# A change to a kernel

A Trainium2 kernel in raw Bass. Each change is traced through the code before it is run; then its result is given, and at the end why.

## The inputs

From the reference program:

~~~python
D_MODEL = 1024
BATCH = 1
SEQ = 512
DEPTH = 1
DEC_BATCH = 8
DEC_SEQ = 8
PAST_LEN = 4096
PAGE_SIZE = 128
N_BRANCH = 4
BR_WIDTH = D_MODEL // 2
SGU_GROUPS = 4
SGU_CHUNK = 128
SGU_GDIM = BR_WIDTH // SGU_GROUPS
LRU_HEADS = 4
LRU_HDIM = BR_WIDTH // LRU_HEADS
CONV_W = 4
LRU_C = 8.0
POOL_WINDOWS = (2, 4, 8, 16)
POOL_GROUPS = len(POOL_WINDOWS)
POOL_GDIM = BR_WIDTH // POOL_GROUPS
POOL_BUF = max(POOL_WINDOWS) - 1
HG_HEADS = 4
HG_DK = BR_WIDTH // HG_HEADS
HG_DV = BR_WIDTH // HG_HEADS
HG_CHUNK = 64
N_MEM = 256
X_HEADS = 4
X_HDIM = D_MODEL // X_HEADS
N_EXPERTS = 16
N_GROUPS = 4
EXPERTS_PER_GROUP = N_EXPERTS // N_GROUPS
TOP_K = 2
D_EXPERT = D_MODEL // 2
DN_ALPHA = (2 * DEPTH) ** 0.25
DN_BETA = (8 * DEPTH) ** -0.25
LN_EPS = 1e-5
RMS_EPS = 1e-6
SPLIT_POINTS = tuple(BR_WIDTH * k for k in range(1, 10))
IN_WIDTH = 9 * BR_WIDTH + N_BRANCH * D_MODEL
kernel_name = 'hybrid_gated_sgu_rglru_pool_hgrn2_moe_step'
~~~

The reference program's inputs, by name, type and shape:

~~~text
x_prompt: float32 [1, 512, 1024]
x_sample: float32 [8, 8, 1024]
mem_prompt: float32 [1, 256, 1024]
cache_mem_k: float32 [1, 8, 256, 4, 256]
cache_mem_v: float32 [1, 8, 256, 4, 256]
state_conv: float32 [1, 8, 3, 512]
state_rglru: float32 [1, 8, 512]
state_pool: float32 [1, 8, 15, 512]
state_hgrn: float32 [1, 8, 4, 128, 128]
ln_in_g: float32 [1024]
ln_in_b: float32 [1024]
w_in: float32 [1, 1024, 8704]
b_in: float32 [1, 8704]
sgu_ln_g: float32 [1, 512]
sgu_ln_b: float32 [1, 512]
sgu_w: float32 [1, 4, 128, 128]
sgu_b: float32 [1, 4, 128]
conv_w: float32 [1, 4, 512]
conv_b: float32 [1, 512]
lru_wr: float32 [1, 4, 128, 128]
lru_br: float32 [1, 512]
lru_wi: float32 [1, 4, 128, 128]
lru_bi: float32 [1, 512]
lru_lambda: float32 [1, 512]
pool_w: float32 [1, 4, 128, 128]
pool_b: float32 [1, 512]
pool_scale: float32 [1, 512]
hgrn_lb: float32 [1, 512]
hgrn_norm_g: float32 [1, 128]
w_branch: float32 [1, 4, 512, 1024]
w_out: float32 [1, 1024, 1024]
x_wq: float32 [1, 1024, 1024]
x_wk: float32 [1, 1024, 1024]
x_wv: float32 [1, 1024, 1024]
x_wo: float32 [1, 1024, 1024]
ln_g: float32 [1, 3, 1024]
ln_b: float32 [1, 3, 1024]
router_w: float32 [1024, 16]
router_b: float32 [16]
e_wg: float32 [1, 16, 1024, 512]
e_wu: float32 [1, 16, 1024, 512]
e_wd: float32 [1, 16, 512, 1024]
~~~

## The kernel

This version passes the check below. Parts that the changes do not touch are left out, as marked.

~~~python
from contextlib import ExitStack
import numpy as np
import concourse.bass as bass
from concourse import mybir
F32 = mybir.dt.float32
I32 = mybir.dt.int32
ALU = mybir.AluOpType
ACT = mybir.ActivationFunctionType
AX = mybir.AxisListType.X
D = 1024
W = 512
TP = 512
NSEQ, LSEQ = 8, 8
TS = NSEQ * LSEQ
T = TP + TS
P = 128
KD = D // P
KW = W // P
TILES = [P] * (TP // P) + [TS]
NT = len(TILES)
HALF = T // 2
PP = HALF * 2 - TP
PH = HALF - PP
NMEM, XH, XD = 256, 4, 256
NE, NG, EPG, DE = 16, 4, 4, 512
ALPHA = 2.0 ** 0.25
LN_EPS, RMS_EPS = 1e-5, 1e-6
CONV_W, POOL_BUF = 4, 15
# ... lines 29 to 36 left out
GU, GV, GY, GX, GC, GQ, GF, GI, GO, GZ = range(10)
# ... lines 38 to 41 left out
PAR_NG = PAR_PS + 4
PAR_N = PAR_NG + 1
C_ID, C_ONE, C_TRI, C_STRI, C_MASK = 0, 128, 256, 384, 512
# ... lines 45 to 48 left out
C_N = C_RC + 4 * 16
# ... lines 50 to 72 left out
def psum_schedule():
    uses, count = {}, [0] * 8
    def add(name, bank):
        uses[name] = (bank, count[bank])
        count[bank] += 1
    turn = {"low": 0, "high": 0}
    def low(name):
        add(name, turn["low"] % 4)
        turn["low"] += 1
# ... lines 82 to 94 stand in the diff
            merge_base = merge_base or list(count)
# ... lines 96 to 102 stand in the diff
    for t in range(NT):
        low(f"mix{t}a")
        low(f"mix{t}b")
        high(f"yT{t}a")
        high(f"yT{t}b")
# ... lines 108 to 135 left out
    return uses, merge_base, moe_base
def z_units():
    out = [("go", h) for h in range(KW)] + [(g, j) for j in range(KW) for g in ("xb", "c")]
    out += [(g, j) for j in range(KW) for g in ("yg", "u")] + [("v", t) for t in range(NT)]
# ... lines 140 to 147 stand in the diff
    total = sum(weight.get(step[1], 1) for step in own)
    count, done = len(rest), 0
    for step in own:
        steps.append(step)
# ... lines 152 to 156 left out
        for _ in range(count):
# ... lines 158 to 183 left out
    for j in range(KW):
        steps.append(("sgu", "product", j))
        merge(1)
        steps.append(("sgu", "out", j))
# ... lines 188 to 194 stand in the diff
        what, h = step[1], step[2]
        if what == "keys":
            return [f"kdT{h}", f"kdS{h}"]
        if what == "state":
            return [f"U{h}", f"US{h}a", f"US{h}b"]
        if what == "diag":
            return [f"L{h}d", f"M{h}d"]
        if what.startswith("lev"):
            n = int(what[3:]) - 1
            if 0 <= n < len(LEVELS):
                return [f"L{h}{n}"] + ([f"M{h}{n}"] if LEVELS[n] <= 4 else [])
            return []
        if what == "out":
            return [f"OP{h}", f"OS{h}"]
        if what == "norm":
            return [f"SP{h}", f"SS{h}"]
        return []
    if step[0] == "states":
        return ["oc", "op", "oq"]
    if step[1] != "product":
# ... lines 215 to 227 stand in the diff
    plan += [(f"wq{c}", 1, f"q{c}3") for c in range(4)]
    plan += [(f"wx{c}", 1, f"att{NT - 1}{'ab'[c // 2]}") for c in range(4)]
    landed, out = [0] * RING, []
    for n, (name, dmas, last) in enumerate(plan):
# ... lines 232 to 236 left out
def trunk(nc, x_p, x_s, mem, ck, cv, st_conv, st_h, st_pool, st_hg, ln_in_g, ln_in_b, w_in, b_in, sgu_g, sgu_b_ln,
# ... lines 238 to 240 left out
    uses, merge_base, moe_base = psum_schedule()
    steps = mixer_steps()
    chunks, first_merge, landed_all = weight_plan()
# ... lines 244 to 248 left out
    with ExitStack() as ctx:
        base = 16512
        def place(name, at, shape, dtype=F32):
            size = int(np.prod(shape[1:]))
            assert base + 4 * (at + size) <= 229344, name
            return nc.alloc_sbuf_tensor_at(name, shape, dtype, offset=base + 4 * at, align_bytes=4)
        def sem(name):
            return ctx.enter_context(nc.semaphore(name))
        ring = place("ring", 0, [P, RING, SLOT])
        xT = place("xT", 12288, [P, KD, T])
# ... lines 259 to 264 left out
        lng = place("lng", 35840, [P, D])
        lnb = place("lnb", 36864, [P, D])
        s_old = place("s_old", 35840, [P, NSEQ, P])
        s_new = place("s_new", 36864, [P, NSEQ, P])
        cst = place("cst", 37888, [P, C_N])
        pc = place("pc", 40520, [P, 120])
# ... lines 271 to 273 left out
        swT = place("swT", 42176, [P, KW, P])
        sbT = place("sbT", 42688, [P, KW, TS])
        x_tok = place("x_tok", 42944, [P, NT, D])
# ... lines 277 to 282 left out
        xpad = place("xpad", 48704, [P, KW, 3 + TP + NSEQ * (3 + LSEQ)])
# ... lines 284 to 286 left out
        pst = place("pst", 52652, [P, KW, NSEQ * POOL_BUF])
        h0 = place("h0", 53132, [P, KW, NSEQ])
        mem_tok = place("mem_tok", 16896, [P, 2, D])
        memT = place("memT", 18944, [P, KD, NMEM])
        par = place("par", 20992, [P, P])
        raw_pool = place("raw_pool", 21120, [P, W])
        raw_conv = place("raw_conv", 21632, [P, W])
# ... lines 294 to 301 stand in the diff
        csum = place("csum", 42944 + 1422, [P, 2, POOL_BUF + TP + NSEQ * (POOL_BUF + LSEQ)])
        sgu_rows = place("sgu_rows", 51116, [P, W])
        sg_g = place("sg_g", 35840, [P, W])
        sg_b = place("sg_b", 36352, [P, W])
        gate = place("gate", 33280, [P, 2, HALF])
# ... lines 307 to 342 left out
        bank = [ctx.enter_context(nc.psum_tensor(f"bank{b}", [P, 512], F32)) for b in range(8)]
        full = [sem(f"bank{b}_full") for b in range(8)]
        free = [sem(f"bank{b}_free") for b in range(8)]
        passed = sem("loop_wait_passed")
        landed = [sem(f"ring{k}_landed") for k in range(RING)]
        def acquire(eng, name):
            b, n = uses[name]
            if n:
                eng.wait_ge(free[b], n)
            return bank[b], full[b]
        def loop_wait(eng, semaphore, value):
            eng.wait_ge(semaphore, value)
            eng.sem_inc(passed, 1)
        def plain_wait(eng, semaphore, value):
            eng.wait_ge(semaphore, value)
        def tiles_used(eng):
            eng.wait_ge(rt_eid, 1)
# ... lines 360 to 365 left out
        def arrived(eng, name):
            b, n = uses[name]
            eng.wait_ge(full[b], n + 1)
            return bank[b], free[b]
# ... lines 370 to 379 stand in the diff
        hg_vm, hg_sub, hg_exp, hg_x, hg_att, hg_rs, hg_done = (
            sem("hgrn_values_masked"), sem("hgrn_level_log"), sem("hgrn_level_decay"), sem("hgrn_level_scaled"),
            sem("hgrn_scores"), sem("hgrn_rms"), sem("hgrn_head_done"))
        hg_snew, hg_stored = sem("hgrn_states_new"), sem("hgrn_states_stored")
        pl_pad, pl_d = sem("pool_padded"), sem("pool_differences")
        lr_c0, lr_y, lr_u, lr_l = sem("lru_abs"), sem("lru_exp"), sem("lru_one_plus"), sem("lru_ln")
        lr_xc, lr_a, lr_m, lr_s, lr_done = (sem("lru_conv"), sem("lru_decay"), sem("lru_square"), sem("lru_root"),
                                            sem("lru_head_done"))
        v_normed, st_cols, sgu_done = sem("spatial_values_normed"), sem("state_columns"), sem("sgu_done")
        mer_add = sem("merge_added")
        b_in_rows = b_in.rearrange("a (c p) -> (a c) p", p=P)
        win = w_in.rearrange("a (k p) n -> p (a k) n", p=P)
        def w1024(w, c):
            return w[0].rearrange("(k p) n -> p k n", p=P)[:, :, 256 * c:256 * c + 256]
        def slot_k8(k):
            return ring[:, k, :].rearrange("p (k n) -> p k n", k=KD)
# ... lines 396 to 399 left out
        table_rest = sem("table_past_tiles_zeroed")
        k_landed, v_landed = ([sem(f"memory_{x}{n}_landed") for n in range(2)] for x in ("keys", "values"))
        att_max, att_prob = sem("scores_max"), sem("probabilities")
        x2_stored, rt_landed, rt_logit, rt_chosen, rt_slots, rt_eid = (
            sem("x2_stored"), sem("router_inputs_landed"), sem("router_scores"), sem("experts_chosen"),
            sem("slots_written"), sem("tile_experts"))
        hot_ready, xg_idx, xg_landed = sem("slot_table_one_hots"), sem("gather_index"), [sem("rows0_gathered"), sem("rows1_gathered")]
        ys_stored, yab_landed = [sem("expert_rows0_stored"), sem("expert_rows1_stored")], [sem("pair0_gathered"), sem("pair1_gathered")]
        landed_hi = [sem(f"ring{k}_landed") for k in range(RING, 2 * RING)]
        mlanded = landed + landed_hi
        combined = sem("expert_rows_combined")
        rows_filled = sem("unused_tiles_filled")
        PAR_LOADS, RAW_LOADS, SMALL_LOADS = 9, 4 + NSEQ, 3
# ... lines 413 to 419 stand in the diff
                    if last is None:
                        i, k = divmod(n - RING - first_merge, 6)
                        u = MERGE_LAST[k]
                        b = 2 + u % 2
                        sp.wait_ge(full[b], merge_base[b] + 8 * i + u // 2 + 1)
                    else:
                        b, use = uses[last]
                        sp.wait_ge(full[b], use + 1)
            def load(n, parts):
# ... lines 429 to 462 stand in the diff
                if k % 3 == 0:
                    src = w_branch[0, bass.ds(br, 1), :, (k // 3) * 512:(k // 3) * 512 + 512]
                    return slot_k4(s), src.rearrange("a (k p) n -> p (a k) n", p=P)
                c = (k // 3) * 2 + k % 3 - 1
                return slot_k8(s), win[:, :, bass.ds(GZ * W + br * D + 256 * c, 256)]
# ... lines 468 to 471 left out
            with sp.Fori(PEEL + 1, 4) as i:
                for k in range(6):
                    u = MERGE_LAST[k]
                    b = 2 + u % 2
                    loop_wait(sp, full[b], i * 8 + (merge_base[b] - 8 + u // 2 + 1))
                    dst, src = merge_parts(3 - i, k)
                    sp.dma_start(dst, src).then_inc(landed[(first_merge + k) % RING], 16)
# ... lines 479 to 493 left out
            for u in range(2):
# ... lines 495 to 497 left out
                for k in range(6):
# ... lines 499 to 501 left out
                    dst, src = expert_parts(e, u, k)
                    sp.dma_start(dst, src).then_inc(mlanded[6 * u + k], 16)
            used = tiles_used(sp)
            with sp.Fori(1, MOE_T // 2) as i:
                for u in range(2):
                    with sp.If(i * 2 + u < used):
                        e = sp.value_load(eid[0:1, bass.ds(i * 2 + u, 1)], min_val=0, max_val=NE - 1)
                        for k in range(6):
                            b = chunk_bank[k]
                            loop_wait(sp, full[b], i * 2 + (moe_base[b] + u - 1))
                            dst, src = expert_parts(e, u, k)
                            sp.dma_start(dst, src).then_inc(mlanded[6 * u + k], 16)
        @block.scalar
        def _(act):
# ... lines 516 to 520 left out
            def copy_out(name, dst, cols, rows=P):
                ps, fr = arrived(act, name)
                act.activation(dst, ps[0:rows, cols[0]:cols[1]] if len(dst.shape) == 2 else
# ... lines 524 to 561 stand in the diff
                b = pc[:, col:col + 1]
                fn = {"yg": ACT.Gelu_apprx_tanh, "q": ACT.Silu, "go": ACT.Silu}.get(g, ACT.Identity)
                at = half * HALF
                if g == "xb":
                    if half == 0:
                        act.activation(xpad[:, j, 3:3 + HALF], ps[:, 0:HALF], fn, bias=b).then_inc(fr, 1)
                    else:
                        act.activation(xpad[:, j, 3 + HALF:3 + TP], ps[:, 0:PH], fn, bias=b)
# ... lines 570 to 578 stand in the diff
                        act.wait_ge(hg_done, h)
                    else:
                        act.wait_ge(x0_stored, 16 * NT)
                    f = f_all[:, h]
                    for half in range(2):
# ... lines 584 to 606 left out
                elif what == "norm":
                    for name, a, b in ((f"SP{h}", 0, TP), (f"SS{h}", TP, T)):
                        ps, fr = arrived(act, name)
                        act.activation(tmp[:, 4, a:b], ps[:, 0:b - a], ACT.Ln, bias=small[:, 32:33],
                                       scale=1.0 / P).then_inc(fr, 1)
# ... lines 612 to 620 stand in the diff
                    act.activation(tmp[:, 1], tmp[:, 1], ACT.Sqrt).then_inc(lr_s, 1)
                if what != "sigmoids":
                    return
# ... lines 624 to 630 left out
                for name, row, dst in ((f"rp{j}", PAR_BR, 1), (f"ip{j}", PAR_BI, 2)):
                    ps, fr = arrived(act, name)
                    act.activation(tmp[:, dst, 0:TP], ps[:, :], ACT.Sigmoid, bias=pc[:, row + j:row + j + 1]).then_inc(fr, 1)
                ps, fr = arrived(act, f"rs{j}")
                act.activation(tmp[:, 1, TP:T], ps[:, 0:TS], ACT.Sigmoid, bias=pc[:, PAR_BR + j:PAR_BR + j + 1])
                act.activation(tmp[:, 2, TP:T], ps[:, TS:2 * TS], ACT.Sigmoid,
                               bias=pc[:, PAR_BI + j:PAR_BI + j + 1]).then_inc(fr, 1)
# ... lines 638 to 641 left out
                act.activation(tmp[:, 1], tmp[:, 1], ACT.Tanh, scale=pc[:, 113 + j:114 + j]).then_inc(lr_a, 1)
            def merge_unit(wait, i, u):
                d = (u // 4) * 2 + (u % 4) // 2
                b = u % 2
                wait(act, full[b], i * 8 + (merge_base[b] + u // 2 + 1))
                wait(act, free[2 + b], i * 8 + (merge_base[2 + b] + u // 2))
# ... lines 648 to 656 stand in the diff
                    lru(step[1], step[2])
                elif step[0] == "merge":
                    if step == ("merge", 0, 0):
# ... lines 660 to 686 left out
            for item in range(ITEMS + 1):
# ... lines 688 to 692 left out
                if item < ITEMS:
                    rows, _, kset, _ = attention_item(item)
# ... lines 695 to 717 left out
            with act.Fori(0, MOE_T // 2) as i:
                for u in range(2):
                    with act.If(i * 2 + u < used):
# ... lines 721 to 725 left out
                        act.activation(hT[:, u], bank[4][:, :].rearrange("p (a b) -> p a b", a=4), ACT.Copy).then_inc(free[4], 1)
                        loop_wait(act, full[5], i * 2 + (moe_base[5] + u + 1))
                        loop_wait(act, ys_stored[u], i * 16 + 16)
                        act.activation(y_out[:, u, 0:512], bank[5][:, :], ACT.Copy).then_inc(free[5], 1)
                        loop_wait(act, free[5], i * 2 + (moe_base[5] + u + 1))
                        loop_wait(act, free[6], i * 2 + (moe_base[6] + u + 1))
# ... lines 732 to 737 left out
        def _(pe):
            ident = cst[:, C_ID:C_ID + P]
            def mm(out, lhsT, rhs, start, stop):
                return pe.matmul(out, lhsT, rhs, start=start, stop=stop)
            def released(name):
                b, n = uses[name]
                pe.wait_ge(free[b], n + 1)
            def arrived_chunk(name):
                slot, value = chunk[name]
# ... lines 747 to 752 stand in the diff
                for e in range(2):
                    for m2 in range(2):
                        c = 2 * k + e
                        m = pe.transpose(ps[:, 256 * e + P * m2:256 * e + P * m2 + P], mem_tok[:, m2, P * c:P * c + P], ident)
# ... lines 757 to 770 stand in the diff
            pe.transpose(ps[:, 0:PAR_N], par[0:PAR_N, :], ident[0:PAR_N, 0:PAR_N]).then_inc(fu, 1)
            pe.wait_ge(ld_raw, 16 * RAW_LOADS)
            ps, fu = acquire(pe, "pst")
            for j in range(KW):
                m = pe.transpose(ps[:, 120 * j:120 * j + 120], raw_pool[0:120, P * j:P * j + P], ident[0:120, 0:120])
# ... lines 776 to 782 left out
            ps, fu = acquire(pe, "sgw")
            for j in range(KW):
                m = pe.transpose(ps[:, P * j:P * j + P], raw_sw[:, j, :], ident)
            m.then_inc(fu, 1)
            ps, fu = acquire(pe, "wbd")
# ... lines 788 to 829 stand in the diff
                    pe.wait_ge(hg_kd, h + 1)
                    ps, fu = acquire(pe, f"kdT{h}")
                    for c in range(4):
                        m = pe.transpose(ps[:, P * c:P * c + P], tmp[:, 4, P * c:P * c + P], ident)
                    m.then_inc(fu, 1)
                    ps, fu = acquire(pe, f"kdS{h}")
                    pe.transpose(ps[0:TS, 0:P], tmp[:, 4, TP:T], ident).then_inc(fu, 1)
                elif what == "state":
# ... lines 838 to 845 left out
                    for s in range(2):
# ... lines 847 to 849 left out
                        mm(ps[:, :], kdT[0:TS, 4, :], rhs, True, True).then_inc(fu, 1)
# ... lines 851 to 887 left out
            def level(name, sname, left, right):
# ... lines 889 to 892 left out
                if sname:
                    ps, fu = acquire(pe, sname)
                    mm(ps[0:TS, 0:TS], left[:, TP:T], right[:, TP:T], True, True).then_inc(fu, 1)
            def both(weights, x, names):
                ps, fu = acquire(pe, names[0])
                mm(ps[:, :], weights, x[:, 0:TP], True, True).then_inc(fu, 1)
                ps, fu = acquire(pe, names[1])
                mm(ps[:, 0:TS], weights, x[:, TP:T], True, True).then_inc(fu, 1)
            def merge_unit(wait, i, u):
                d, half, gk, pk = (u // 4) * 2 + (u % 4) // 2, u % 2, (1, 2, 4, 5)[u // 4], (0, 3)[u // 8]
# ... lines 903 to 905 left out
                wait(pe, free[half], i * 8 + (merge_base[half] + u // 2))
                g_w = slot_k8((first_merge + gk) % RING)
                for k in range(KD):
                    m = mm(bank[half][:, 0:HALF], g_w[:, k, P * (d % 2):P * (d % 2) + P],
                           xT[:, k, half * HALF:half * HALF + HALF], k == 0, k == KD - 1)
                m.then_inc(full[half], 1)
                wait(pe, free[2 + half], i * 8 + (merge_base[2 + half] + u // 2))
                p_w = slot_k4((first_merge + pk) % RING)
                for k in range(KW):
# ... lines 915 to 923 stand in the diff
                    if step[2] == 0:
                        if step[1] == 0:
                            pe.wait_ge(hg_done, KW)
# ... lines 927 to 971 left out
            def token_major(name, x, w, t):
                rows = TILES[t]
                for s in range(2):
                    ps, fu = acquire(pe, f"{name}{t}{'ab'[s]}")
                    for c in range(2):
                        slot = arrived_chunk(f"{w}{2 * s + c}")
# ... lines 978 to 989 left out
            for c in range(4):
                slot = arrived_chunk(f"wq{c}")
# ... lines 992 to 1013 left out
            for item in range(ITEMS + 1):
                if item < ITEMS:
                    rows, at, kset, fresh = attention_item(item)
# ... lines 1017 to 1032 left out
                if item:
                    it = item - 1
                    rows, at, kset, fresh = attention_item(it)
# ... lines 1036 to 1039 left out
                    for s in range(2):
                        ps, fu = acquire(pe, f"PT{it}{'ab'[s]}")
                        for e in range(4):
                            h, m2 = 2 * s + e // 2, e % 2
# ... lines 1044 to 1133 left out
        def _(dve):
# ... lines 1135 to 1139 left out
            def released(name):
                b, n = uses[name]
                dve.wait_ge(free[b], n + 1)
# ... lines 1143 to 1162 left out
            def norm_tiles(get, g, b, done, before=None):
                first = n_ln[0]
                for t in range(NT + 1):
                    if t < NT:
                        if before:
                            before(t)
# ... lines 1169 to 1177 stand in the diff
                b, e1, x2, kk, e4, x5 = (tmp[:, n] for n in range(6))
                q, qe, f = q_all[:, h], f_all[:, h], f_all[:, h]
                bs = b[:, TP:T].rearrange("p (a c) -> p a c", c=LSEQ)
                bp = b[:, 0:TP].rearrange("p (a c) -> p a c", c=P)
                if what == "prep":
                    dve.wait_ge(hg_ln, h + 1)
                    link(dve.scalar_tensor_tensor(x2, f, 0.0, e4, ALU.min, ALU.subtract))
                    dve.tensor_tensor_scan(b, cst[:, C_RH:C_RH + T], x2, 0.0, ALU.mult, ALU.add).then_inc(hg_b, 1)
# ... lines 1186 to 1235 left out
                elif what.startswith("lev"):
                    n = int(what[3:])
                    if n < len(LEVELS):
                        step, size = LEVELS[n], (T if LEVELS[n] <= 4 else TP)
                        src = b[:, 0:size].rearrange("p (a u c) -> p a u c", u=2, c=step)
                        dst = (e1 if n % 2 == 0 else e4)[:, 0:size].rearrange("p (a u c) -> p a u c", u=2, c=step)
# ... lines 1242 to 1288 left out
            def pool(what, j):
# ... lines 1290 to 1299 left out
                src = c
                for n in range(j + 1):
                    h = 1 << n
                    lo = 2 * h - 1
                    dst = csum[:, n % 2, :]
                    link(dve.tensor_tensor(dst[:, lo:], src[:, lo:], src[:, lo - h:LP + NSEQ * LS - h], ALU.add))
                    src = dst
# ... lines 1307 to 1410 left out
            def merge_unit(wait, i, u, first=False, second=False):
                d, half = (u // 4) * 2 + (u % 4) // 2, u % 2
# ... lines 1413 to 1441 left out
            def freed(name, ins):
                b, n = uses[name]
                ins.then_inc(free[b], 1)
                dve.wait_ge(free[b], n + 1)
            def residual(name, t):
                rows = TILES[t]
                for s in range(2):
                    ps, _ = arrived(dve, f"{name}{t}{'ab'[s]}")
                    x = x_tok[0:rows, t, 512 * s:512 * s + 512]
# ... lines 1451 to 1457 stand in the diff
            for item in range(ITEMS + 1):
                if item < ITEMS:
                    rows = attention_item(item)[0]
                    m, p = smx[0:rows, item % 2, :], prob[item % 2][0:rows]
                    for s in range(2):
                        ps, _ = arrived(dve, f"S{item}{'ab'[s]}")
                        link(dve.tensor_reduce(m[:, 2 * s:2 * s + 2], ps[0:rows, :].rearrange("p (a c) -> p a c", a=2), AX, ALU.max))
                    dve.tensor_scalar(m[:, 0:4], m[:, 0:4], -XD ** -0.5, None, ALU.mult).then_inc(att_max, 1)
                if item:
                    r, at, _, _ = attention_item(item - 1)
# ... lines 1468 to 1472 left out
                if item < ITEMS:
# ... lines 1474 to 1476 left out
                    dve.tensor_tensor(p, p, m[:, 8:12].unsqueeze(2).to_broadcast([rows, XH, NMEM]), ALU.mult).then_inc(att_prob, 1)
# ... lines 1478 to 1512 left out
            link(dve.tensor_reduce(col["m2"], by(arr["scratch"], 4), AX, ALU.max))
# ... lines 1514 to 1542 left out
            slot = by(arr["slot"], NE)
# ... lines 1544 to 1550 left out
            link(dve.tensor_tensor(arr["slot"], arr["slot"], arr["chosen"], ALU.mult))
# ... lines 1552 to 1586 left out
            with dve.Fori(0, MOE_T // 2) as i:
                for u in range(2):
                    with dve.If(i * 2 + u < used):
# ... lines 1590 to 1593 left out
                        dve.tensor_copy(xgT[:, 1 - u, 4:8, :], bank[3][:, :].rearrange("p (a b) -> p a b", a=4)).then_inc(free[3], 1)
                        loop_wait(dve, full[6], i * 2 + (moe_base[6] + u + 1))
                        loop_wait(dve, ys_stored[u], i * 16 + 16)
                        dve.tensor_copy(y_out[:, u, 512:1024], bank[6][:, :]).then_inc(free[6], 1)
# ... lines 1598 to 1608 left out
            norm_tiles(tile_of, lng, lnb, ln_out, combine)
        @block.gpsimd
        def _(pool):
            def rows_of(ap):
# ... lines 1613 to 1621 stand in the diff
            pool.memset(small[:, 32:33], RMS_EPS).then_inc(zeroed, 1)
            pool.memset(small[:, 33:34], 1.0).then_inc(zeroed, 1)
            pool.memset(xpad[:, :, 0:3], 0.0).then_inc(zeroed, 1)
            at = 0
            for src in (b_in_rows, conv_w[0].rearrange("k (c p) -> (k c) p", p=P),
                        *(v.rearrange("a (c p) -> (a c) p", p=P) for v in (conv_b, lru_br, lru_bi, lru_lam, pool_b, pool_s)),
                        norm_g):
                pool.dma_start(par[at:at + src.shape[0], :], src).then_inc(ld_par, 16)
# ... lines 1630 to 1641 left out
            pool.dma_start(wp[:], pool_w[0].rearrange("h c d -> c h d")).then_inc(ld_small, 16)
            load_rows(bias_i[:], b_in[0, GI * W:GI * W + W], ld_bias)
            load_rows(bias_v[:], b_in[0, GV * W:GV * W + W], ld_bias)
# ... lines 1645 to 1655 stand in the diff
            def add_bias(buf, rows, name):
                pool.wait_ge(ld_bias, 32)
                for t in range(NT):
                    released(f"{name}{t}_0")
                    v = buf[0:TILES[t], t, :]
                    pool.tensor_tensor(v, v, rows[0:TILES[t]], ALU.add).then_inc(biased, 1)
            add_bias(i_tok, bias_i, "i")
            for h in range(KW):
# ... lines 1664 to 1666 left out
                else:
                    pool.wait_ge(ln_out, NT)
# ... lines 1669 to 1676 left out
            for j in range(KW):
# ... lines 1678 to 1688 left out
                pool.tensor_copy(cs[:, :, POOL_BUF:], ob[:, 2, j, TP:T].rearrange("p (b t) -> p b t", b=NSEQ)).then_inc(pl_pad, 1)
# ... lines 1690 to 1696 left out
            pool.dma_start(o_sgu[0].rearrange("b t c -> (b t) c"), v_tok[0:TS, 4, :]).then_inc(out_stored, 16)
# ... lines 1698 to 1702 left out
            for dst, src in outs:
                pool.dma_start(dst, src).then_inc(out_stored, 16)
            pool.wait_ge(sgu_done, KW)
            pool.wait_ge(v_normed, NT + 2)
            for t in range(NT):
# ... lines 1708 to 1719 stand in the diff
            def load_memory(n, values):
                item = loads[n]
                kset = attention_item(item)[2]
# ... lines 1723 to 1727 left out
                src = prompt[0, 0] if item == 0 else samples[0, item - 4]
                dst, landed_kv = ((kv_k, k_landed), (kv_v, v_landed))[values]
                pool.dma_start(dst[kset][:], src.rearrange("(m p) h d -> p m (h d)", p=P)).then_inc(landed_kv[kset], 16)
            load_memory(0, 0)
            for n in range(len(loads)):
# ... lines 1733 to 1735 left out
                if n == 1:
                    pool.wait_ge(ln_out, 2 * NT)
# ... lines 1738 to 1774 left out
            for t in range(NT):
                pool.wait_ge(ln_out, 3 * NT + t + 1)
                dst = y_p[0, P * t:P * t + P, :] if t < NT - 1 else y_s.rearrange("b t d -> (b t) d")
# ... lines 1778 to 1788 left out
def kernel(**inputs):
# ... lines 1790 to 1797 left out
    for name, a in named:
        arrays[f"in_{name}_dram"] = a
        args.append(nc.dram_tensor(f"in_{name}_dram", a.shape, _mybir.dt.from_np(a.dtype), kind="ExternalInput").ap())
    for i, shape in enumerate(_OUTS):
        args.append(nc.dram_tensor(f"out_{i}_dram", shape, _mybir.dt.float32, kind="ExternalOutput").ap())
# ... lines 1803 to 1805 left out
~~~

## The check

Each version is built for the chip and then run in the instruction-level simulator with its race detector on. The run must end, and the outputs must be finite and agree with the reference within bounds. A version can fail by a data race, a semaphore race, a deadlock, NaN or inf, wrong values, a read of memory that it has not written, or a refusal by the build. The simulator fills memory that was never written with NaN and refuses most reads of bytes that still belong to an earlier tile. The race detector takes semaphore waits and drains, with what follows from them, as order. Queue order serves between TensorE's matmuls and transposes, except in the row-tile case below; on another engine it does not order a compute instruction's write after an earlier compute instruction's read, whatever the distance. It also counts as data races, when nothing orders them, two engines on one PSUM bank and 32-partition quadrant, reads included; two matmuls from different row tiles of one tiling mode into one bank and quadrant; and two Pool instructions in which different Q7 cores both read or both write the same 16 partitions, the cores being counted from each operand's start partition. A wait on an engine's compute instruction covers its earlier compute instructions. Most reads of SBUF or PSUM bytes last written under another tensor's name are refused, padding included.

## Change 1, to the kernel above

~~~diff
--- before.py
+++ after.py
@@ -82,13 +82,11 @@
     def high(name):
         add(name, 4 + turn["high"] % 4)
         turn["high"] += 1
-    for name in [f"memT{k}" for k in range(4)] + ["par", "pst", "cst", "sgw", "wbd"]:
-        high(name)
-    for k in range(8):
-        low(f"kv{k}")
     for t in range(NT):
         high(f"xT{t}a")
         high(f"xT{t}b")
+    for name in [f"memT{k}" for k in range(4)] + ["par", "pst", "cst", "sgw", "wbd"]:
+        high(name)
     merge_base = None
     for step in mixer_steps():
         if step[0] == "merge":
@@ -96,7 +94,7 @@
             add(f"mg{step[1]}_{step[2]}", step[2] % 2)
             add(f"mp{step[1]}_{step[2]}", 2 + step[2] % 2)
         for name in step_units(step):
-            (low if step[0] == "z" else high)(name)
+            (low if step[0] in ("z", "kv") else high)(name)
     for b in range(4):
         count[b] += (4 - PEEL) * 8
     turn["low"] = 0
@@ -140,8 +138,13 @@
     return out
 def mixer_steps():
     steps = [("z", "i", t, 0) for t in range(NT)]
-    steps += [("z", g, h, n) for h in range(KW) for g in ("q", "f") for n in range(2)]
+    steps += [("z", g, 0, n) for g in ("q", "f") for n in range(2)]
     rest = [("z", g, j, n) for g, j in z_units() for n in range(1 if g == "v" else 2)]
+    for c in range(8):
+        rest.insert(4 * c + 2, ("kv", c))
+    for h in range(1, KW):
+        at = 15 * h - 13
+        rest[at:at] = [("z", g, h, n) for g in ("q", "f") for n in range(2)]
     own = [("hgrn", what, h) for h in range(KW) for what in ["prep", "keys", "state", "diag"]
            + [f"lev{n}" for n in range(len(LEVELS) + 2)] + ["out", "norm"]]
     weight = {"prep": 5, "keys": 2, "out": 2, "norm": 3}
@@ -188,7 +191,15 @@
     merge(len(units))
     steps.append(("states",))
     return steps
+def step_chunks(step):
+    if step[0] == "kv":
+        return [f"w{'kv'[step[1] // 4]}{step[1] % 4}"]
+    g, j = step[1:3]
+    pair = {"q": "qf", "f": "qf", "xb": "xc", "c": "xc", "yg": "yu", "u": "yu"}
+    return [f"{g}0", f"{g}1"] if g in ("i", "v") else [f"go{j // 2}" if g == "go" else f"{pair[g]}{j}"]
 def step_units(step):
+    if step[0] == "kv":
+        return [f"kv{step[1]}"]
     if step[0] == "z":
         return [f"{step[1]}{step[2]}_{step[3]}"]
     if step[0] == "hgrn":
@@ -215,13 +226,14 @@
         return []
     return [f"{name}{step[2]}" for name in {"pool": ("pp", "ps"), "lru": ("rp", "ip", "rs"), "sgu": ("gp", "gs")}[step[0]]]
 def weight_plan():
-    plan = [(f"wk{c}", 1, f"kv{c}") for c in range(4)] + [(f"wv{c}", 1, f"kv{4 + c}") for c in range(4)]
-    plan += [(f"i{c}", 1, f"i{NT - 1}_0") for c in range(2)]
-    plan += [(f"qf{h}", 2, f"f{h}_1") for h in range(KW)]
-    plan += [(f"go{c}", 1, f"go{2 * c + 1}_1") for c in range(2)]
-    plan += [(f"xc{j}", 2, f"c{j}_1") for j in range(KW)]
-    plan += [(f"yu{j}", 2, f"u{j}_1") for j in range(KW)]
-    plan += [(f"v{c}", 1, f"v{NT - 1}_0") for c in range(2)]
+    first, last = [], {}
+    for step in mixer_steps():
+        if step[0] in ("z", "kv"):
+            for name in step_chunks(step):
+                if name not in last:
+                    first.append(name)
+                last[name] = step_units(step)[0]
+    plan = [(name, 2 if name[:2] in ("qf", "xc", "yu") else 1, last[name]) for name in first]
     before = len(plan)
     plan += [(f"merge{i}_{k}", 1, f"mp{i}_{MERGE_LAST[k]}" if i < PEEL else None) for i in range(4) for k in range(6)]
     plan += [(f"wo{c}", 1, f"mix{NT - 1}{'ab'[c // 2]}") for c in range(4)]
@@ -294,8 +306,7 @@
         raw_h = place("raw_h", 22144, [P, W])
         raw_sw = place("raw_sw", 22656, [P, KW, P])
         raw_sb = place("raw_sb", 23168, [P, KW, TS])
-        k_stage = place("k_stage", 30720, [P, 2, D])
-        v_stage = place("v_stage", 32768, [P, 2, D])
+        kv_stage = place("kv_stage", 16896, [P, 4, 2, NMEM])
         small = place("small", 53164, [P, 44])
         st_out = place("st_out", 30720, [P, 3, W])
         cpad = place("cpad", 42944, [P, 2, POOL_BUF + TP + NSEQ * (POOL_BUF + LSEQ)])
@@ -370,10 +381,12 @@
         ld_x, ld_rows, ld_cst, ld_par, ld_raw, ld_small, ld_bias = (
             sem("x_landed"), sem("norm_rows_landed"), sem("constants_landed"), sem("params_landed"),
             sem("raw_states_landed"), sem("mixer_weights_landed"), sem("bias_rows_landed"))
+        x_in = [sem(f"x{t}_landed") for t in range(NT)]
         zeroed, mem_landed, s0_landed = sem("zeroed"), sem("memory_landed"), sem("hgrn_state_landed")
         dve_step, act_step, pool_step = sem("vector_step"), sem("scalar_step"), sem("gpsimd_step")
         ln_var, ln_std, ln_out = sem("norm_variance"), sem("norm_deviation"), sem("norm_written")
-        x0_stored, kv_stored, out_stored = sem("x0_stored"), sem("memory_kv_stored"), sem("outputs_stored")
+        x0_stored, out_stored = sem("x0_stored"), sem("outputs_stored")
+        kv_stored = [sem(f"memory_stage{k}_stored") for k in range(4)]
         biased = sem("token_major_biased")
         hg_ln, hg_b, hg_e, hg_d, hg_k, hg_kd = (sem("hgrn_log"), sem("hgrn_cumulated"), sem("hgrn_decay"),
                                                 sem("hgrn_tail_log"), sem("hgrn_tail"), sem("hgrn_keys"))
@@ -413,7 +426,9 @@
         block = ctx.enter_context(nc.Block())
         @block.sync
         def _(sp):
-            sp.dma_start(mem_tok[:], mem[0].rearrange("(m p) n -> p m n", p=P)).then_inc(mem_landed, 16)
+            for t in range(NT):
+                src = x_p[0, P * t:P * t + P, :] if t < NT - 1 else x_s.rearrange("b t d -> (b t) d")
+                sp.dma_start(x_tok[0:TILES[t], t, :], src).then_inc(x_in[t], 16)
             def slot_free(n):
                 if n >= RING:
                     last = chunks[n - RING][3]
@@ -429,34 +444,22 @@
                 slot_free(n)
                 for dst, src in parts:
                     sp.dma_start(dst, src).then_inc(landed[chunks[n][1]], 16)
-            n = 0
-            for w in (x_wk, x_wv):
-                for c in range(4):
-                    load(n, [(slot_k8(chunks[n][1]), w1024(w, c))])
-                    n += 1
             def columns(g, at, size):
                 return win[:, :, g * W + at:g * W + at + size]
-            def pair(n, ga, gb, j):
-                s = slot_k8(chunks[n][1])
-                load(n, [(s[:, :, 0:P], columns(ga, j * P, P)), (s[:, :, P:2 * P], columns(gb, j * P, P))])
-            for c in range(2):
-                load(n, [(slot_k8(chunks[n][1]), columns(GI, 256 * c, 256))])
-                n += 1
-            for h in range(KW):
-                pair(n, GQ, GF, h)
-                n += 1
-            for c in range(2):
-                load(n, [(slot_k8(chunks[n][1]), columns(GO, 256 * c, 256))])
-                n += 1
-            for j in range(KW):
-                pair(n, GX, GC, j)
-                n += 1
-            for j in range(KW):
-                pair(n, GY, GU, j)
-                n += 1
-            for c in range(2):
-                load(n, [(slot_k8(chunks[n][1]), columns(GV, 256 * c, 256))])
-                n += 1
+            pairs = {"qf": (GQ, GF), "xc": (GX, GC), "yu": (GY, GU)}
+            for n in range(first_merge):
+                name, slot = chunks[n][0], slot_k8(chunks[n][1])
+                kind, c = name[:-1], int(name[-1])
+                if kind in pairs:
+                    ga, gb = pairs[kind]
+                    load(n, [(slot[:, :, 0:P], columns(ga, c * P, P)), (slot[:, :, P:2 * P], columns(gb, c * P, P))])
+                elif kind in ("wk", "wv"):
+                    load(n, [(slot, w1024(x_wk if kind == "wk" else x_wv, c))])
+                else:
+                    load(n, [(slot, columns({"i": GI, "go": GO, "v": GV}[kind], 256 * c, 256))])
+                if n == 1:
+                    sp.dma_start(mem_tok[:], mem[0].rearrange("(m p) n -> p m n", p=P)).then_inc(mem_landed, 16)
+            n = first_merge
             assert n == first_merge
             def merge_parts(br, k):
                 s = (first_merge + k) % RING
@@ -524,38 +527,17 @@
                                ps[0:rows, cols[0]:cols[1]].rearrange("p (a b) -> p a b", a=dst.shape[1]),
                                ACT.Copy).then_inc(fr, 1)
             act.dma_start(cst[:], cst_in).then_inc(ld_cst, 16)
-            for k in range(4):
-                copy_out(f"memT{k}", memT[:, 2 * k:2 * k + 2, :], (0, 512))
             def deviation(n, rows):
                 act.wait_ge(ln_var, n + 1)
                 o = 16 * (n % 2)
                 act.activation(small[0:rows, o + 15:o + 16], small[0:rows, o + 14:o + 15], ACT.Sqrt).then_inc(ln_std, 1)
-            for k in range(8):
-                if k < NT:
-                    deviation(k, TILES[k])
-                st = k_stage if k < 4 else v_stage
-                copy_out(f"kv{k}", st[:, :, 256 * (k % 4):256 * (k % 4) + 256], (0, 512))
             n_ln = NT
-            copy_out("par", pc[:, 0:PAR_N], (0, PAR_N))
-            copy_out("pst", pst[:], (0, 480))
-            ps, fr = arrived(act, "cst")
-            for j in range(KW):
-                dst = xpad[:, j, 3 + TP:].rearrange("p (b t) -> p b t", b=NSEQ)[:, :, 0:3]
-                act.activation(dst, ps[:, 24 * j:24 * j + 24].rearrange("p (b t) -> p b t", b=NSEQ), ACT.Copy)
-            act.activation(h0[:], ps[:, 96:128].rearrange("p (a b) -> p a b", a=KW), ACT.Copy).then_inc(fr, 1)
-            copy_out("sgw", swT[:], (0, 512))
-            copy_out("wbd", sbT[0:TS], (0, 256), TS)
-            for t in range(NT):
-                for s in range(2):
-                    copy_out(f"xT{t}{'ab'[s]}", xT[:, 4 * s:4 * s + 4, t * P:t * P + TILES[t]], (0, 4 * TILES[t]))
             def z_out(step):
                 _, g, j, half = step
                 name = step_units(step)[0]
                 ps, fr = arrived(act, name)
                 if g in ("i", "v"):
                     rows = TILES[j]
-                    if g == "i" and j == 0:
-                        act.wait_ge(kv_stored, 32)
                     act.activation((i_tok if g == "i" else v_tok)[0:rows, j, :], ps[0:rows, :], ACT.Copy).then_inc(fr, 1)
                     return
                 col = {"u": GU, "yg": GY, "xb": GX, "c": GC, "q": GQ, "f": GF, "go": GO}[g] * KW + j
@@ -570,9 +552,42 @@
                         dst = xpad[:, j, 3 + TP:].rearrange("p (b t) -> p b t", b=NSEQ)[:, :, 3:]
                         act.activation(dst, ps[:, PH:HALF].rearrange("p (b t) -> p b t", b=NSEQ), fn, bias=b).then_inc(fr, 1)
                     return
+                if (g, j, half) == ("u", 0, 0):
+                    for k in range(4):
+                        act.wait_ge(kv_stored[k], 32)
                 dst = {"u": ob[:, 0, j], "yg": ob[:, 1, j], "c": ob[:, 2, j], "go": ob[:, 3, j],
                        "q": q_all[:, j], "f": f_all[:, j]}[g]
                 act.activation(dst[:, at:at + HALF], ps[:, 0:HALF], fn, bias=b).then_inc(fr, 1)
+            def released(eng, name):
+                b, n = uses[name]
+                eng.wait_ge(free[b], n + 1)
+            def kv_out(c):
+                if c >= 4:
+                    act.wait_ge(kv_stored[c % 4], 16)
+                copy_out(f"kv{c}", kv_stage[:, c % 4], (0, 512))
+                released(act, f"kv{c}")
+                out = (o_mk, o_mv)[c // 4][0, 0].rearrange("(m p) h d -> p m (h d)", p=P)
+                act.dma_start(out[:, :, 256 * (c % 4):256 * (c % 4) + 256], kv_stage[:, c % 4]).then_inc(kv_stored[c % 4], 16)
+            for t in range(NT + 2):
+                if t < NT:
+                    deviation(t, TILES[t])
+                if 1 <= t <= NT:
+                    for s in range(2):
+                        copy_out(f"xT{t - 1}{'ab'[s]}", xT[:, 4 * s:4 * s + 4, (t - 1) * P:(t - 1) * P + TILES[t - 1]],
+                                 (0, 4 * TILES[t - 1]))
+                if t >= 2:
+                    z_out(("z", "i", t - 2, 0))
+            for k in range(4):
+                copy_out(f"memT{k}", memT[:, 2 * k:2 * k + 2, :], (0, 512))
+            copy_out("par", pc[:, 0:PAR_N], (0, PAR_N))
+            copy_out("pst", pst[:], (0, 480))
+            ps, fr = arrived(act, "cst")
+            for j in range(KW):
+                dst = xpad[:, j, 3 + TP:].rearrange("p (b t) -> p b t", b=NSEQ)[:, :, 0:3]
+                act.activation(dst, ps[:, 24 * j:24 * j + 24].rearrange("p (b t) -> p b t", b=NSEQ), ACT.Copy)
+            act.activation(h0[:], ps[:, 96:128].rearrange("p (a b) -> p a b", a=KW), ACT.Copy).then_inc(fr, 1)
+            copy_out("sgw", swT[:], (0, 512))
+            copy_out("wbd", sbT[0:TS], (0, 256), TS)
             def hgrn(what, h):
                 if what == "prep":
                     if h:
@@ -612,9 +627,6 @@
                     released(act, f"SP{h}")
                     released(act, f"SS{h}")
                     act.activation(tmp[:, 4], tmp[:, 4], ACT.Exp, scale=-0.5).then_inc(hg_rs, 1)
-            def released(eng, name):
-                b, n = uses[name]
-                eng.wait_ge(free[b], n + 1)
             def lru(what, j):
                 if what == "scan":
                     act.wait_ge(lr_m, j + 1)
@@ -648,9 +660,11 @@
                 col = i * (-8) + (PAR_BIN + GZ * KW + 8 * 3 + d)
                 act.activation(gate[:, b, :], bank[b][:, 0:HALF], ACT.Sigmoid,
                                bias=pc[:, bass.ds(col, 1)]).then_inc(free[b], 1)
-            for step in steps:
+            for step in steps[NT:]:
                 if step[0] == "z":
                     z_out(step)
+                elif step[0] == "kv":
+                    kv_out(step[1])
                 elif step[0] == "hgrn":
                     hgrn(step[1], step[2])
                 elif step[0] == "lru":
@@ -747,6 +761,49 @@
                 pe.wait_ge(landed[slot], value)
                 return slot
             pe.wait_ge(ld_cst, 16)
+            def turn_tokens(name, source, t, ready, value):
+                pe.wait_ge(ready, value)
+                rows = TILES[t]
+                for s in range(2):
+                    ps, fu = acquire(pe, f"{name}{t}{'ab'[s]}")
+                    for e in range(4):
+                        c = 4 * s + e
+                        m = pe.transpose(ps[:, rows * e:rows * e + rows], source[0:rows, t, P * c:P * c + P],
+                                         ident[0:rows, 0:rows])
+                    m.then_inc(fu, 1)
+            def z_mm(step):
+                _, g, j, half = step
+                ps, fu = acquire(pe, step_units(step)[0])
+                if g in ("i", "v"):
+                    rows = TILES[j]
+                    for c in range(2):
+                        slot = arrived_chunk(f"{g}{c}")
+                        for k in range(KD):
+                            m = mm(ps[0:rows, 256 * c:256 * c + 256], xT[:, k, P * j:P * j + rows],
+                                   slot_k8(slot)[:, k, :], k == 0, k == KD - 1)
+                    m.then_inc(fu, 1)
+                    return
+                slot = arrived_chunk(step_chunks(step)[0])
+                at = P * (j % 2) if g == "go" else {"q": 0, "f": P, "xb": 0, "c": P, "yg": 0, "u": P}[g]
+                for k in range(KD):
+                    m = mm(ps[:, 0:HALF], slot_k8(slot)[:, k, at:at + P], xT[:, k, half * HALF:half * HALF + HALF],
+                           k == 0, k == KD - 1)
+                m.then_inc(fu, 1)
+            def kv_mm(c):
+                slot = arrived_chunk(step_chunks(("kv", c))[0])
+                ps, fu = acquire(pe, f"kv{c}")
+                for m2 in range(2):
+                    for k in range(KD):
+                        m = mm(ps[:, 256 * m2:256 * m2 + 256], memT[:, k, P * m2:P * m2 + P], slot_k8(slot)[:, k, :],
+                               k == 0, k == KD - 1)
+                m.then_inc(fu, 1)
+            for t in range(NT + 1):
+                if t < NT:
+                    turn_tokens("xT", x_tok, t, ln_out, t + 1)
+                if t:
+                    released(f"xT{t - 1}a")
+                    released(f"xT{t - 1}b")
+                    z_mm(("z", "i", t - 1, 0))
             pe.wait_ge(mem_landed, 16)
             for k in range(4):
                 ps, fu = acquire(pe, f"memT{k}")
@@ -757,14 +814,6 @@
                 m.then_inc(fu, 1)
             for k in range(4):
                 released(f"memT{k}")
-            for c in range(8):
-                slot = arrived_chunk(f"w{'kv'[c // 4]}{c % 4}")
-                ps, fu = acquire(pe, f"kv{c}")
-                for m2 in range(2):
-                    for k in range(KD):
-                        m = mm(ps[:, 256 * m2:256 * m2 + 256], memT[:, k, P * m2:P * m2 + P], slot_k8(slot)[:, k, :],
-                               k == 0, k == KD - 1)
-                m.then_inc(fu, 1)
             pe.wait_ge(zeroed, 3)
             pe.wait_ge(ld_par, PAR_LOADS * 16)
             ps, fu = acquire(pe, "par")
@@ -788,42 +837,6 @@
             for j in range(KW):
                 m = pe.transpose(ps[0:TS, TS * j:TS * j + TS], raw_sb[0:TS, j, :], ident[0:TS, 0:TS])
             m.then_inc(fu, 1)
-            def turn_tokens(name, source, t, ready, value):
-                pe.wait_ge(ready, value)
-                rows = TILES[t]
-                for s in range(2):
-                    ps, fu = acquire(pe, f"{name}{t}{'ab'[s]}")
-                    for e in range(4):
-                        c = 4 * s + e
-                        m = pe.transpose(ps[:, rows * e:rows * e + rows], source[0:rows, t, P * c:P * c + P],
-                                         ident[0:rows, 0:rows])
-                    m.then_inc(fu, 1)
-            for t in range(NT):
-                turn_tokens("xT", x_tok, t, ln_out, t + 1)
-            for t in range(NT):
-                released(f"xT{t}a")
-                released(f"xT{t}b")
-            place_of = {"q": ("qf", 0), "f": ("qf", 1), "xb": ("xc", 0), "c": ("xc", 1), "yg": ("yu", 0), "u": ("yu", 1)}
-            def z_mm(step):
-                _, g, j, half = step
-                ps, fu = acquire(pe, step_units(step)[0])
-                if g in ("i", "v"):
-                    rows = TILES[j]
-                    for c in range(2):
-                        slot = arrived_chunk(f"{g}{c}")
-                        for k in range(KD):
-                            m = mm(ps[0:rows, 256 * c:256 * c + 256], xT[:, k, P * j:P * j + rows],
-                                   slot_k8(slot)[:, k, :], k == 0, k == KD - 1)
-                    m.then_inc(fu, 1)
-                    return
-                if g == "go":
-                    slot, at = arrived_chunk(f"go{j // 2}"), P * (j % 2)
-                else:
-                    slot, at = arrived_chunk(f"{place_of[g][0]}{j}"), P * place_of[g][1]
-                for k in range(KD):
-                    m = mm(ps[:, 0:HALF], slot_k8(slot)[:, k, at:at + P], xT[:, k, half * HALF:half * HALF + HALF],
-                           k == 0, k == KD - 1)
-                m.then_inc(fu, 1)
             def hgrn(what, h):
                 hc = slice(P * h, P * h + P)
                 if what == "keys":
@@ -915,9 +928,11 @@
                     rhs = ob[:, bass.ds(3 - i, 1), k, half * HALF:half * HALF + HALF].rearrange("p a n -> p (a n)")
                     m = mm(bank[2 + half][:, 0:HALF], p_w[:, k, P * (d % 4):P * (d % 4) + P], rhs, k == 0, k == KW - 1)
                 m.then_inc(full[2 + half], 1)
-            for step in steps:
+            for step in steps[NT:]:
                 if step[0] == "z":
                     z_mm(step)
+                elif step[0] == "kv":
+                    kv_mm(step[1])
                 elif step[0] == "hgrn":
                     hgrn(step[1], step[2])
                 elif step[0] == "merge":
@@ -1169,9 +1184,8 @@
                         norm_stats(get(t), TILES[t])
                     if t:
                         norm_apply(first + t - 1, get(t - 1), g, b, TILES[t - 1], done)
-            dve.wait_ge(ld_x, 16 * NT)
             dve.wait_ge(ld_rows, 32)
-            norm_tiles(lambda t: x_tok[0:TILES[t], t, :], lng, lnb, ln_out)
+            norm_tiles(lambda t: x_tok[0:TILES[t], t, :], lng, lnb, ln_out, lambda t: dve.wait_ge(x_in[t], 16))
             def cview(col, rows, shape):
                 return cst[0:rows, col:col + shape[1]].unsqueeze(1).to_broadcast([rows, shape[0], shape[1]])
             def hgrn(what, h):
@@ -1451,7 +1465,7 @@
                     freed(f"{name}{t}{'ab'[s]}", dve.scalar_tensor_tensor(x, x, ALPHA, ps[0:rows, :], ALU.mult, ALU.add))
             def tile_of(t):
                 return x_tok[0:TILES[t], t, :]
-            dve.wait_ge(ld_x, 32 * NT)
+            dve.wait_ge(ld_x, 16 * NT)
             dve.wait_ge(ld_rows, 112)
             dve.wait_ge(rows_filled, 16)
             norm_tiles(tile_of, lng, lnb, ln_out, lambda t: residual("mix", t))
@@ -1613,9 +1627,6 @@
                 return ap.unsqueeze(0).broadcast_to([P, ap.shape[0]])
             def load_rows(dst, src, s=None):
                 pool.dma_start(dst, rows_of(src)).then_inc(s or ld_rows, 16)
-            for t in range(4):
-                pool.dma_start(x_tok[:, t, :], x_p[0, P * t:P * t + P, :]).then_inc(ld_x, 16)
-            pool.dma_start(x_tok[0:TS, 4, :], x_s.rearrange("b t d -> (b t) d")).then_inc(ld_x, 16)
             load_rows(lng[:], ln_in_g)
             load_rows(lnb[:], ln_in_b)
             pool.memset(raw_sb[0:TS], 0.0).then_inc(zeroed, 1)
@@ -1645,11 +1656,6 @@
             for t in range(NT):
                 pool.wait_ge(ln_out, t + 1)
                 pool.dma_start(x0_d[P * t:P * t + TILES[t], :], x_tok[0:TILES[t], t, :]).then_inc(x0_stored, 16)
-            for (st, out, k) in ((k_stage, o_mk, 3), (v_stage, o_mv, 7)):
-                for c in range(k - 3, k + 1):
-                    b, n = uses[f"kv{c}"]
-                    pool.wait_ge(free[b], n + 1)
-                pool.dma_start(out[0, 0].rearrange("(m p) h d -> p m (h d)", p=P), st[:]).then_inc(kv_stored, 16)
             def released(name):
                 b, n = uses[name]
                 pool.wait_ge(free[b], n + 1)
@@ -1708,12 +1714,13 @@
                 pool.dma_start(x_tok[0:TILES[t], t, :], x0_d[P * t:P * t + TILES[t], :]).then_inc(ld_x, 16)
             load_rows(lng[:], ln_g[0, 0])
             load_rows(lnb[:], ln_b[0, 0])
-            pool.wait_ge(ld_x, 32 * NT)
+            pool.wait_ge(ld_x, 16 * NT)
             spare = MOE_T - MOE_MIN
             pool.dma_start(ys_d[MOE_MIN * P:].rearrange("(t p) n -> p t n", p=P),
                            x_tok[:, 0:1, :].to_broadcast([P, spare, D])).then_inc(rows_filled, 16)
             pool.dma_start(rw[:], rt_w.rearrange("(k p) e -> p k e", p=P)).then_inc(rt_landed, 16)
-            pool.wait_ge(kv_stored, 32)
+            for k in range(4):
+                pool.wait_ge(kv_stored[k], 32)
             pool.wait_ge(mer_add, 3 * 16)
             pool.wait_ge(out_stored, 16 * 7)
             loads = [0] + list(range(4, ITEMS))
~~~

### Trace

1. Hunks in order.
- `psum_schedule`: xT is counted first on banks 4-7, then memT, par, pst, cst, sgw, wbd; kv units go to low banks 0-3 in step order.
- `mixer_steps`: eight ("kv", c) steps and the q/f steps of heads 1-3 are put into `rest`.
- `step_chunks`, `step_units`, `weight_plan`: ring order is derived from the step order.
- `kv_stage` replaces `k_stage`/`v_stage`, at word 16896.
- Semaphores: `x_in[t]` is new and `kv_stored` becomes four.
- sync: x loads move here, weights are loaded by name, and `mem_tok` follows chunk 1.
- scalar: a prologue pipelines deviation, xT and i; memT/par/... come later; `kv_out` stores from this queue.
- tensor: the same prologue, then memT, par...; kv runs inside `steps[NT:]`.
- vector: `x_in` waits. gpsimd: x loads and kv stores removed, `ld_x` counts halved.

2. Step order. Before insertion `rest` holds 8 go, 16 xb/c, 16 yg/u and 5 v. After both insertions it reads go0 (two), q1,q1,f1,f1, kv0, go1 (two), go2_0, kv1, go2_1, go3 (two), kv2, xb0 (two), q2,q2,f2,f2, c0_0, kv3, c0_1, xb1 (two), kv4, c1 (two), xb2_0, kv5, xb2_1, q3,q3,f3,f3, c2 (two), kv6, xb3 (two), c3_0, kv7, c3_1, then yg0. That is 65 items. Does any head's prep come before its q/f? The lines that hand out `rest` are partly left out; `count` and `total` suggest an even spread, about 16 items a head. q1/f1 end at item 5, q2/f2 at 20, q3/f3 at 35, against about 16, 32 and 48. Each lands before its prep, with room; go of each head also lands early.

3. Ring. `ring` ends at word 12288; a k8 slot is 2048 words, so RING is 6. First-use order: i0,i1,qf0,go0,qf1,wk0 | go1,wk1,wk2,xc0,qf2,wk3 | xc1,wv0,xc2,wv1,qf3,wv2 | xc3,wv3,yu0,yu1,yu2,yu3 | v0,v1. There are 26 chunks, the same number as before, so `first_merge` is unchanged. Can chunk n wait on a last use that comes after its own first use? go1 (6) needs i4; xc0 (9) needs go1_1, the last user of go0, done; xc1 (12) needs go3_1, done; wv1 (15) needs c0_1, done; xc3 (18) needs c1_1; yu0 (20) needs c2_1; v0 (24) needs c3_1; v1 needs kv7. Every last use precedes in tensor order. No cycle. Two loads of one slot are separated by the `full` wait, itself after the earlier landing, so `landed` is unambiguous.

4. Prologue, deadlock. Tensor: xT0, then xT1, `released` xT0, i0; xT2 reuses banks 4,5, freed by the scalar copy of xT0. Scalar: deviation 0; deviation 1, xT0; deviation 2, xT1, i0. Deviation 1 needs only stats 1, which Vector runs before apply 0; that apply uses deviation 0. Middle trip t=3 on scalar: deviation 3, xT2, i1. Last, t=6: i4 alone, matching the tensor trip t=5. i4 takes bank 0 after i0 is freed, which scalar did at t=2. Every wait points backward.

5. Prologue data. x_tok tile t is written by sync and read by Vector after `x_in[t]` at 16; Vector's only unguarded entry was the old `ld_x` wait, now replaced by `before`. Reload: `ld_x` now counts five DMAs, 80, and both printed waits say `16 * NT`. i matmul of tile t waits for both xT halves. `cst` is waited before `turn_tokens`.

6. i_tok. The removed `act.wait_ge(kv_stored, 32)` protected the old stages at 30720-34816. Those tensors are gone, so no memory stage remains there.

7. kv_stage spans 4·2·256 = 2048 words, 16896-18944, exactly mem_tok's bytes. Is mem_tok still being read when kv0 is copied? `kv_mm` comes after the memT transposes on the tensor queue, and kv0's `full` wait covers them. Is the stage read under its own name? `copy_out` writes all 512 words of slot c%4, `released(act, ...)` waits for that copy to complete, then the DMA issues. Reuse by c+4 waits for `kv_stored[c % 4]` at 16; the Trainium skill's DMA page says the full 16 means all data landed. The second store is issued after that wait, so 32 is unambiguous.

8. What is later laid on 16896 and up? The definition of `ob` is left out; the u wait implies that ob starts there: [4,4,576] words would give u 16896-19200, yg 19200-21504, c from 21504. On that layout u0 waits for all four at 32. memT (18944-20992) is last read by kv7, before yg0 on the tensor queue, and yg0's `full` covers it. The raw tensors and par are read by transposes before q0, hence before c0. Closed on that layout.

9. `pc`. Scalar writes it from "par" and later reads it as bias on the same queue. The old order between them came from xT copies made after par, and these now come before. Does another wait remain? High uses: xT 0-9, memT 10-13 on banks 6,7,4,5, par 14 on bank 6, pst 7, cst 4, sgw 5, wbd 18 on bank 6. `acquire(pe, "wbd")` therefore waits for the bank 6 release made by par's copy. q0 follows on the tensor queue and scalar waits for q0's `full`. The write is ordered before the read.

10. Other moved set-up. The `zeroed` wait and the par/raw waits still precede q0. pst, h0, swT, sbT and xpad's head columns are scalar writes before any z copy after i; a later wait on scalar's release covers them. memT is `released` before par, so kv reads are ordered.

11. Banks. Low units total the same as before, so `merge_base` keeps its values; PE, scalar and schedule all follow the one step list. Two sequential start/stop groups in one kv bank use disjoint columns, the second opening after the first is finished, so nothing accumulated is lost.

12. DRAM. The eight stores write disjoint 256-column ranges of o_mk and o_mv. `load_memory` comes after all four sums reach 32. The slice of `p m (h d)` is legal, and scalar may issue DMAs.

13. Unprinted: Vector's step dispatch for "kv", and any other `ld_x` wait.

14. Weighing. Ring order, prologue and stage reuse all close. The riskiest new access is scalar's read of `pc` after the reordered par copy; `acquire(pe, "wbd")` on bank 6 closes it. The next is kv_stage over mem_tok and u, closed by kv0's `full` wait for mem_tok and by `kv_stored[k]` at 32 for u. The forecast is a pass.

Verdict before the run: it passes the check (chance of passing: 80 in 100).

### Result

The version passed the check.

## Why change 1 passed

A near version failed with a semaphore race:

~~~text
SemaphoreRace: Activation (I-684) waits for semaphore $145 memory_kv_stored >= 16, which can be met by Activation (I-592) (incremented it to 16) and also by Activation (I-667) (incremented it to 64): on hardware the wait may pass after either.
~~~

From that version to this one (the hunks that bear on the fault; 3 others are left out):

~~~diff
--- before.py
+++ after.py
@@ -383,5 +386,6 @@
         dve_step, act_step, pool_step = sem("vector_step"), sem("scalar_step"), sem("gpsimd_step")
         ln_var, ln_std, ln_out = sem("norm_variance"), sem("norm_deviation"), sem("norm_written")
-        x0_stored, kv_stored, out_stored = sem("x0_stored"), sem("memory_kv_stored"), sem("outputs_stored")
+        x0_stored, out_stored = sem("x0_stored"), sem("outputs_stored")
+        kv_stored = [sem(f"memory_stage{k}_stored") for k in range(4)]
         biased = sem("token_major_biased")
         hg_ln, hg_b, hg_e, hg_d, hg_k, hg_kd = (sem("hgrn_log"), sem("hgrn_cumulated"), sem("hgrn_decay"),
@@ -559,9 +564,9 @@
             def kv_out(c):
                 if c >= 4:
-                    act.wait_ge(kv_stored, 16 * (c - 3))
+                    act.wait_ge(kv_stored[c % 4], 16)
                 copy_out(f"kv{c}", kv_stage[:, c % 4], (0, 512))
                 released(act, f"kv{c}")
                 out = (o_mk, o_mv)[c // 4][0, 0].rearrange("(m p) h d -> p m (h d)", p=P)
-                act.dma_start(out[:, :, 256 * (c % 4):256 * (c % 4) + 256], kv_stage[:, c % 4]).then_inc(kv_stored, 16)
+                act.dma_start(out[:, :, 256 * (c % 4):256 * (c % 4) + 256], kv_stage[:, c % 4]).then_inc(kv_stored[c % 4], 16)
             for t in range(NT + 2):
                 if t < NT:
~~~

The easiest place to break was the reuse of a `kv_stage` slot. `kv_out(4)` copies over the slot whose store `kv_out(0)` issued, while the stores of slots 1 to 3 may also be in flight. `act.wait_ge(kv_stored[c % 4], 16)` keeps it right: before this wait, only that slot's first store can raise that semaphore.

The near version had one `kv_stored` and waited for `16 * (c - 3)`, which is 16 at c = 4. Four stores had then been issued on it, adding up to 64. Its message says the wait "can be met by" I-592 (to 16) "and also by" I-667 (to 64). At 16 a store, these are the first and the fourth store; the message itself gives only the engine, the instruction numbers, the semaphore and the values. The rule is in the message, a wait that different increments can meet. The Trainium skill's DMA page says the same of two DMAs in flight on one semaphore and asks for one semaphore per in-flight slot.

The other tight place is the order of scalar's `pc` write before its use as bias. `wbd` is the fifth use of bank 6, so its `acquire` waits for the fourth release, which is the copy of `par`. q0 follows on the tensor queue, and scalar waits for q0's `full`.

On a chip. No chip run of this version is shown, and a pass in the simulator leaves that open.

The trace in hindsight. The forecast was right. Step 7 decided it, with "Reuse by c+4 waits for `kv_stored[c % 4]` at 16"; it is the wait whose shared form failed. Step 14 ranked `pc` above this slot reuse, though the near run failed on the reuse. Recounted: 65 items, 26 chunks in the stated order, RING 6, `kv_stage` 16896 to 18944 and `wbd` as the fifth use of bank 6 all hold. Step 2 rested on left-out lines for the spread of `rest`, step 6 for the place of `i_tok`, and step 8 guessed where `ob` starts. Step 13 left open the "kv" dispatch on Vector and any unseen `ld_x` wait; the pass settles these for the check only.

To carry over. When one store is split into several DMAs from reused staging slots, check that each reuse wait counts its own slot's DMA, and that every store on its semaphore which it does not count is ordered after the wait or after the stores it counts, since stores in flight on a shared semaphore can otherwise meet it in any order.
